# A change to a kernel

A Trainium2 kernel in raw Bass. Each change is traced through the code before it is run; then its result is given, and at the end why.

## The inputs

From the reference program:

~~~python
D_MODEL = 1024
BATCH = 1
SEQ = 512
DEPTH = 2
CTX_LEN = 256
GRID_W = 64
N_MIXERS = 2
N_A_LAYERS = (DEPTH + N_MIXERS - 1) // N_MIXERS
N_B_LAYERS = DEPTH // N_MIXERS
DN_HEADS = 8
DN_HEAD_DIM = D_MODEL // DN_HEADS
DN_INNER = DN_HEADS * DN_HEAD_DIM
DN_CONV = 5
DN_CHUNK = 64
DN_PROJ = 4 * DN_INNER + 4 * DN_HEADS
DA_HEADS = 8
DA_HEAD_DIM = D_MODEL // (2 * DA_HEADS)
DA_INNER = 2 * DA_HEADS * DA_HEAD_DIM
DA_QBLOCK = 128
ROPE_BASE = 10000.0
PEER_HEADS = 8
PEER_NKEYS = 128
PEER_NEXPERTS = PEER_NKEYS * PEER_NKEYS
PEER_DKEY = 256
PEER_TOPK = 16
PEER_TOKBLOCK = 128
PEER_V_SCALE = 0.5
ADA_SCALE = 0.5
EPS = 1e-6
kernel_name = 'hybrid_deltanet_diffattn_peer_dit'
~~~

The reference program's inputs, by name, type and shape:

~~~text
x: float32 [1, 512, 1024]
c: float32 [1, 1024]
ctx: float32 [1, 256, 1024]
c_ctx: float32 [1024]
ada_w: float32 [2, 1024, 6144]
ada_b: float32 [2, 6144]
norm1_g: float32 [2, 1024]
norm2_g: float32 [2, 1024]
dn_w_in: float32 [1, 1024, 4128]
dn_conv: float32 [1, 5, 3072]
dn_a_log: float32 [1, 2, 8]
dn_dt_bias: float32 [1, 2, 8]
dn_norm_g: float32 [1, 128]
dn_w_out: float32 [1, 1024, 1024]
da_w_qkv: float32 [1, 1024, 3072]
da_q_norm_g: float32 [1, 64]
da_k_norm_g: float32 [1, 64]
da_lambda: float32 [1, 4, 64]
da_subln_g: float32 [1, 128]
da_w_out: float32 [1, 1024, 1024]
peer_wq: float32 [2, 1024, 2048]
peer_keys: float32 [2, 8, 2, 128, 128]
peer_u: float32 [2, 16384, 1024]
peer_v: float32 [2, 16384, 1024]
~~~

## The kernel

This version passes the check below. Parts that the changes do not touch are left out, as marked.

~~~python
from contextlib import ExitStack
import math
import numpy as np
import concourse.bass as bass
from concourse import mybir
F32 = mybir.dt.float32
F32R = mybir.dt.float32r
U32 = mybir.dt.uint32
ALU = mybir.AluOpType
ACT = mybir.ActivationFunctionType
AX = mybir.AxisListType
ds = bass.ds
D = 1024
KC = D // 128
CTX, LAT = 256, 512
T = CTX + LAT
HEADS = 8
EPS = 1e-6
NCH = T // 128
NG = 16
TOPK = 16
# ... lines 22 to 29 stand in the diff
LIN0 = -8 * O_DN
# ... lines 31 to 42 left out
    same = i // 64 == j // 64
# ... lines 44 to 46 left out
    where, at, cols = {}, 0, []
# ... lines 48 to 55 left out
    row, col = (tok // 64).astype(np.float32), (tok % 64).astype(np.float32)
    ang = np.concatenate([row[:, None] * inv, col[:, None] * inv], 1).astype(np.float32)
    return np.ascontiguousarray(np.stack([np.tile(np.cos(ang).T, (4, 1)), np.tile(np.sin(ang).T, (4, 1))], 1))
def backbone(nc, io, where):
    with ExitStack() as ctx:
        sems = {}
        def sem(name):
            if name not in sems:
                sems[name] = ctx.enter_context(nc.semaphore(name))
            return sems[name]
# ... lines 66 to 69 left out
        def at(name, shape, dt=F32, place=None):
# ... lines 71 to 76 left out
        def C(name):
            return const[:, where[name]:where[name] + 128]
# ... lines 79 to 81 left out
        hT = at("hT", [128, KC, T])
        oT = at("oT", [128, KC, T], place=here())
# ... lines 84 to 97 left out
        lin = ctx.enter_context(nc.psum_tensor("lin", [128, 4, 512], F32))
        aux = ctx.enter_context(nc.psum_tensor("aux", [128, 4, 512], F32))
# ... lines 100 to 116 left out
        def Rg(a, w):
            assert a + w <= ARENA
            return arena[:, a:a + w]
# ... lines 120 to 176 left out
        qT = Rg(0, 8 * T).rearrange("p (c n) -> p c n", n=T)
        kT = Rg(8 * T, 8 * T).rearrange("p (c n) -> p c n", n=T)
        vtok = Rg(16 * T, 8 * T).rearrange("p (c n) -> p c n", n=D)
# ... lines 180 to 186 stand in the diff
        assert A0 + D + 5 * T + 256 + 2 * LAT <= ARENA
        sqa, rta = [pr[0][0], pr[0][1]], [pr[1][0], pr[1][1]]
# ... lines 189 to 195 left out
        class Steps:
            def __init__(self, eng, name):
                self.eng, self.sem, self.n = eng, sem(name), 0
            def mark(self, ins):
                ins.then_inc(self.sem, 1)
                self.n += 1
# ... lines 202 to 226 left out
        def _(sp):
            sp.dma_start(params, io["params"]).then_inc(sem("params_ready"), 16)
            sp.dma_start(const[:, :], io["const"]).then_inc(sem("const_ready"), 16)
            ada_loads(sp, 0)
            sp.dma_start(hT[:, :, :], io["x"]).then_inc(sem("x_ready"), 16)
            sp.dma_start(wab, io["w_ab"]).then_inc(sem("wab_ready"), 16)
            for i in range(8):
# ... lines 234 to 248 stand in the diff
                for i in range(8):
# ... lines 250 to 276 left out
            def peer(L, segs):
# ... lines 278 to 282 left out
                with pe.Fori(0, nt) as n:
# ... lines 284 to 289 left out
                    pe.wait_ge(sem("tk_chosen"), n + (u0 + 1))
# ... lines 291 to 298 stand in the diff
                        for q in range(nt * i // 2, nt * (i + 1) // 2):
                            pe.wait_ge(sem("gb_hot"), n * (4 * nt) + (q0 + q + 1))
                            pe.wait_ge(sem("gb_kept"), n * (4 * nt) + (q0 + q + 1))
                            for t in range(4):
                                k = 4 * (q % 4) + t
                                for j in (1, 2):
                                    last = nc.tensor.matmul(aux[:, q % 4, 128 * t:128 * t + 128], hot[0][:, k, :],
# ... lines 306 to 313 stand in the diff
                with pe.Fori(o_v, o_v + 16) as o:
# ... lines 315 to 345 left out
            pe.wait_ge(sem("ada_row"), 3 + O_DN)
# ... lines 347 to 355 left out
            for t in range(NCH):
                for kc in range(KC):
                    for k, x in enumerate((aL, aH)):
                        last = nc.tensor.matmul(aux[:, 2, 32 * t:32 * t + 32],
                                                x[:, kc, 128 * t:128 * t + 128].bitcast(F32), wab[:, kc, :],
                                                start=kc + k == 0, stop=kc + k == KC)
# ... lines 362 to 369 stand in the diff
                                 C(f"until{d}"), g_[:, :, 8 * d:8 * d + 8], start=True, stop=True)
            nc.tensor.matmul(aux[:, 3, 128:224], C("ones"), g_.rearrange("p c n -> p (c n)"),
# ... lines 372 to 379 stand in the diff
                    last = nc.tensor.matmul(out[:, h, :], lhs(h), rhs(h), start=start, stop=stop)
# ... lines 381 to 386 left out
            def delta(n, chunk):
                for hg in range(2):
# ... lines 389 to 404 left out
                            last = nc.tensor.transpose(out[:, h, :], vts[d][:, h, :], C("ident"))
# ... lines 406 to 428 left out
                            last = nc.tensor.transpose(out[:, h, :], kts[d][:, h, :], C("ident"))
# ... lines 430 to 434 left out
                    for d in range(2):
                        pe.wait_ge(sem(f"q_decayed{d}"), n * 2 + hg + 1)
                        out0, out1 = bank(d, 0), bank(d, 1)
                        for h in range(4):
                            nc.tensor.matmul(out0[:, h, :], state[2 * hg + d][:, h, :], egq[d][:, h, :],
                                             start=True, stop=False)
                            last = nc.tensor.matmul(out0[:, h, :], dl[d][:, h, :], Em[d][:, h, :],
# ... lines 442 to 464 stand in the diff
            lin_octet(O_QKV + 1, LIN1)
# ... lines 466 to 485 left out
            with pe.Fori(0, LAT // 128) as n:
# ... lines 487 to 519 stand in the diff
        def _(act):
            step = Steps(act, "act_step")
            def high(o, i):
                act.wait_ge(w_ready[i % 8], o * 16 + (16 + 16 * (i // 8) - 16 * O_DN))
                nc.scalar.copy(wH[:, i % 2, :, :], raw[:, i % 4, :, :]).then_inc(w_high, 1)
# ... lines 525 to 528 left out
            def norm(q, segs, h_count):
                t0 = segs[0][0]
                if h_count:
                    act.wait_ge(sem("h_done"), h_count)
                for kc in range(KC):
                    nc.scalar.activation(nT[:, kc, t0:T], hT[:, kc, t0:T], ACT.Square).then_inc(sem("norm_sq"), 1)
# ... lines 535 to 538 left out
                nc.scalar.activation(nrt[:, t0:T], nrt[:, t0:T], ACT.Exp, scale=-0.5).then_inc(sem("norm_root"), 1)
# ... lines 540 to 553 left out
            def peer(L, segs):
                o_wq, o_u, o_v, nt, u0, off = peer_shape(L)
                t0 = segs[0][0]
                act.dma_start(keys, io["keys"][L]).then_inc(sem("keys_ready"), 16)
# ... lines 558 to 569 left out
                with act.Fori(0, nt) as n:
                    step.restart()
                    nc.scalar.copy(qs, pqT[:, :, ds(n * 128 + t0, 128)]).then_inc(sem("tk_query"), 1)
# ... lines 573 to 578 left out
                    nc.scalar.activation(chosen[2], chosen[2], ACT.Exp).then_inc(sem("tk_exp"), 1)
                    for i in range(6, 8):
                        gelu(n, i)
                    act.wait_ge(sem("tk_turned"), n + (u0 + 1))
# ... lines 583 to 590 stand in the diff
                        gelu(n + nt, i)
                        for q in range(nt * i // 2, nt * (i + 1) // 2):
# ... lines 593 to 600 left out
                            if q % 4 == 3:
                                act.wait_ge(sem("gb_kept"), n * (4 * nt) + (q0 + q + 5))
# ... lines 603 to 610 stand in the diff
                    act.dma_start(ggate[b][:, t0:T, :].rearrange("p n c -> p (n c)"),
                                  gate_dram[ds(g, 1), :, 8 * t0:8 * T].rearrange("o p x -> (o p) x"))\
# ... lines 613 to 616 left out
                def product(c, i, ahead):
                    act.wait_ge(sem("p_mul"), c + (128 * L + 1))
                    nc.scalar.copy(prodH[:, i // 4, i % 4, t0:T], hb[i % 2][:, t0:T]).then_inc(sem("p_high"), 1)
# ... lines 620 to 643 left out
                act.sem_inc(sem("u_read"), 1)
# ... lines 645 to 651 left out
            def head_norm(base, iters, src, segs, e, sq=sq, rt=rt, split=False):
                t0 = segs[0][0]
                with act.Fori(0, iters) as n:
# ... lines 655 to 667 left out
                    for b in range(2):
                        nc.scalar.activation(rt[b][:, t0:T], rt[b][:, t0:T], ACT.Exp, scale=-0.5).then_inc(sem("hn_root"), 1)
            act.sem_inc(lin_free, 2)
            act.sem_inc(sem("ada_row"), 3)
# ... lines 672 to 678 stand in the diff
            for b in range(2):
                act.sem_inc(sem(f"gb_stored{b}"), 16)
                act.sem_inc(sem(f"h_stored{b}"), 16)
            for x in ("bank_read00", "bank_read01", "bank_read10", "bank_read11"):
                act.sem_inc(sem(x), 1)
# ... lines 684 to 693 left out
            with act.Fori(0, 3) as n:
# ... lines 695 to 700 left out
                for i in range(8):
# ... lines 702 to 705 left out
                    nc.scalar.copy(xp[b][:, 6 + CTX:6 + T], lin[:, 2 * b + 1, :]).then_inc(lin_free, 1)
# ... lines 707 to 709 left out
            for i in range(8):
# ... lines 711 to 718 stand in the diff
            step(nc.scalar.activation(a_log, a_log, ACT.Exp))
            act.wait_ge(sem("gate_abs"), 1)
            step(nc.scalar.activation(gtmp[:, 96:192], gtmp[:, 96:192], ACT.Exp, scale=-1.0))
# ... lines 722 to 724 left out
            nc.scalar.activation(kdf, kdf, ACT.Exp)
            nc.scalar.activation(dec.rearrange("p c n -> p (c n)"), aux[:, 3, 128:224], ACT.Exp)
# ... lines 727 to 734 stand in the diff
                        act.wait_ge(sem(f"diff_done{d}"), n * 2 + hg + 1)
                        nc.scalar.activation(egq[d], lin[:, 2 * d, :].rearrange("p (h n) -> p h n", n=128), ACT.Exp)\
                            .then_inc(sem(f"bank_read{d}0"), 1)
                    for d in range(2):
                        nc.scalar.activation(Em[d], Em[d], ACT.Exp).then_inc(sem(f"pair_decay{d}"), 1)
                    for d in range(2):
# ... lines 741 to 766 stand in the diff
            copy_octets(O_QKV, 1, lambda m, i: qT[:, i:i + 1, :], ONLY_LAT)
            copy_octets(O_QKV + 1, 1, lambda m, i: kT[:, i:i + 1, :], ALL)
# ... lines 769 to 775 left out
            nc.scalar.activation(lam[:, 0:2], lam[:, 0:2], ACT.Exp).then_inc(sem("lam_exp"), 1)
# ... lines 777 to 779 left out
            head_norm(32, 4, lambda n, b: one(kT, n, b), ALL, eps, sqa, rta)
            with act.Fori(0, LAT // 128) as n:
# ... lines 782 to 805 stand in the diff
            peer(1, ONLY_LAT)
        @block.gpsimd
        def _(pool):
# ... lines 809 to 815 left out
            nc.gpsimd.memset(eps, EPS).then_inc(sem("eps_ready"), 1)
# ... lines 817 to 824 stand in the diff
            nc.gpsimd.memset(oT[:, :, :], 0.0).then_inc(sem("o_zero"), 1)
            def delta(n, chunk):
                for hg in range(2):
                    for d in range(2):
                        H = slice(4 * hg, 4 * hg + 4)
                        pool.wait_ge(sem(f"state_ready{d}"), n * 2 + hg + 1)
                        nc.gpsimd.tensor_copy(gby[d], cols(g_[:, ds(chunk[d], 1), 8 * d + 4 * hg:8 * d + 4 * hg + 4]
                                              .rearrange("p o n -> p (o n)"))).then_inc(sem(f"staged{d}"), 1)
                        c = ds(chunk[d] * 128, 128)
                        nc.gpsimd.tensor_copy(kts[d], qkvT[:, 8 + 4 * hg:12 + 4 * hg, c])
                        nc.gpsimd.tensor_copy(vts[d], qkvT[:, 16 + 4 * hg:20 + 4 * hg, c]).then_inc(sem(f"staged{d}"), 1)
                    for d in range(2):
                        pool.wait_ge(sem(f"bank_read{d}0"), n * (2 * USES[0]) + hg * USES[0] + 1 + DB(0))
# ... lines 838 to 848 stand in the diff
                pool.wait_ge(sem("at_used"), n + 1)
                nc.gpsimd.tensor_copy(qst, qT[:, :, ds(n * 128 + CTX, 128)]).then_inc(sem("at_query"), 1)
            low_parts(O_DAOUT, O_END)
        @block.vector
        def _(dve):
# ... lines 854 to 871 left out
            def head_norm(base, iters, src, segs, gain, gate=None, rt=rt, sq=sq, split=False):
                t0 = segs[0][0]
                with dve.Fori(0, iters) as n:
                    step.restart()
                    for b in range(2):
# ... lines 877 to 879 left out
                        ins = V.scalar_tensor_tensor(out, x, gain(b), rt[b][:, t0:T], ALU.mult, ALU.mult)
                        if gate:
                            step(ins)
                            ins = V.tensor_tensor(out, out, gate(n, b)[:, t0:T], ALU.mult)
                        if split:
# ... lines 885 to 887 left out
                            ins = V.tensor_tensor(low, sq[b][:, t0:T], high.bitcast(F32), ALU.subtract)
# ... lines 889 to 899 left out
            for q in range(4):
                a = 48 * (q // 2) + 24 * (q % 2) + 8
                ins = V.scalar_tensor_tensor(gsc[:, q, :, :], mod[:, a:a + 8, :], 1.0, cols(norm_g[:, 8 * q:8 * q + 8], 2),
                                             ALU.add, ALU.mult)
                step(ins)
            dve.sem_inc(sem("mod_ready"), 1)
            norm(0, ALL)
            with dve.Fori(0, 3) as n:
                step.restart()
                for i in range(8):
# ... lines 910 to 915 left out
                    for k in range(1, 5):
                        ins = V.scalar_tensor_tensor(co[b][:, 0:W], xp[b][:, k:k + W], w[k], co[b][:, 0:W],
                                                     ALU.mult, ALU.add)
                        if k < 4:
# ... lines 920 to 927 stand in the diff
            step(V.tensor_tensor(x3, ab[:, :, 1, :], dt_bias.unsqueeze(1).to_broadcast([128, NCH, 16]), ALU.add))
# ... lines 929 to 938 left out
            dve.wait_ge(sem("gates_exp"), 1)
# ... lines 940 to 947 stand in the diff
            dve.wait_ge(sem("o_zero"), 1)
            for d in range(2):
                dve.sem_inc(sem(f"state_ready{d}"), 1)
            def delta(n, chunk):
                step.restart()
                for hg in range(2):
# ... lines 954 to 966 left out
                    for d in range(2):
# ... lines 968 to 972 left out
                        dve.sem_inc(sem(f"bank_read{d}1"), 1)
# ... lines 974 to 977 left out
                    for d in range(2):
                        step(TT(Tm[d], full(d, 0), heads4(C(f"level{d}_0")), ALU.mult))
                        dve.sem_inc(sem(f"bank_read{d}0"), 1)
                        TT(Tm[d], heads4(C("ident")), Tm[d], ALU.subtract).then_inc(sem(f"inverse{d}"), 1)
                    for lv in range(1, 7):
                        for d in range(2):
                            read(d, 0, TT(gby[d], full(d, 0), heads4(C(f"level{d}_{lv}")), ALU.mult))
                        for d in range(2):
# ... lines 986 to 992 left out
                            dve.sem_inc(sem(f"bank_read{d}0"), 1)
                            dve.sem_inc(sem(f"inverse{d}"), 1)
# ... lines 995 to 1003 left out
                    for d in range(2):
# ... lines 1005 to 1009 left out
# ... lines 1010 to 1024 stand in the diff
            def residual(o, segs, gate_at):
                for i in range(8):
                    dve.wait_ge(tile_done, 8 * o + i + 1 - ADA)
                    for k, (a, w) in enumerate(segs):
                        c = 0 if a == CTX else 1
                        ins = V.scalar_tensor_tensor(hT[:, i, a:a + w], lin[:, 2 * (i % 2) + k, 0:w],
                                                     mod[:, gate_at + i, c:c + 1], hT[:, i, a:a + w], ALU.mult, ALU.add)
                    step(ins)
                    dve.sem_inc(lin_free, 1)
# ... lines 1034 to 1041 stand in the diff
                with dve.Fori(0, nt) as n:
# ... lines 1043 to 1096 left out
                    step(V.reduce_sum(gsum[:, 0:8], gate3, AX.X))
# ... lines 1098 to 1105 stand in the diff
                    step.restart()
# ... lines 1107 to 1110 left out
                    for q in range(4 * nt):
                        dve.wait_ge(sem("gb_sum"), n * (4 * nt) + (q0 + q + 1))
                        for t in range(4):
                            k, c = 4 * (q % 4) + t, 4 * q + t
                            V.tensor_scalar(hot[0][:, k, :], C("iota"), bidx[:, 0, c:c + 1], None, ALU.is_equal)
                            for j, gate in ((1, bhigh[:, c:c + 1].bitcast(F32)), (2, bidx[:, 3, c:c + 1])):
                                last = V.tensor_scalar(hot[j][:, k, :], C("iota"), bidx[:, 1, c:c + 1], gate,
                                                       ALU.is_equal, ALU.mult)
# ... lines 1119 to 1126 stand in the diff
                        .then_inc(sem("p_mul"), 1)
# ... lines 1128 to 1166 left out
                dve.wait_ge(lin_free, 16 * (o_v + 16) + offv + 2)
# ... lines 1168 to 1175 stand in the diff
            V.reduce_sum(lam[:, 0:2], lamv[:, :, 0, :], AX.X).then_inc(sem("lam_sums"), 1)
# ... lines 1177 to 1195 left out
            with dve.Fori(0, LAT // 128) as n:
                step.restart()
                def maxima(h):
# ... lines 1199 to 1232 stand in the diff
    from concourse import bacc
# ... lines 1234 to 1247 left out
    weights = np.concatenate(parts, 0)
# ... lines 1249 to 1270 left out
    io = {k: nc.dram_tensor(f"in_{k}", v.shape, F32, kind="ExternalInput").ap() for k, v in arrays.items()}
    io["out"] = nc.dram_tensor("out_0", (128, KC, LAT), F32, kind="ExternalOutput").ap()
# ... lines 1273 to 1276 left out
~~~

## The check

Each version is built for the chip and then run in the instruction-level simulator with its race detector on. The run must end, and the outputs must be finite and agree with the reference within bounds. A version can fail by a data race, a semaphore race, a deadlock, NaN or inf, wrong values, a read of memory that it has not written, or a refusal by the build. The simulator fills memory that was never written with NaN and refuses most reads of bytes that still belong to an earlier tile. The race detector takes semaphore waits and drains, with what follows from them, as order. Queue order serves between TensorE's matmuls and transposes, except in the row-tile case below; on another engine it does not order a compute instruction's write after an earlier compute instruction's read, whatever the distance. It also counts as data races, when nothing orders them, two engines on one PSUM bank and 32-partition quadrant, reads included; two matmuls from different row tiles of one tiling mode into one bank and quadrant; and two Pool instructions in which different Q7 cores both read or both write the same 16 partitions, the cores being counted from each operand's start partition. A wait on an engine's compute instruction covers its earlier compute instructions. Most reads of SBUF or PSUM bytes last written under another tensor's name are refused, padding included.

## Change 1, to the kernel above

~~~diff
--- before.py
+++ after.py
@@ -22,8 +22,6 @@
 LAMBDA_INIT = 0.8 - 0.6 * math.exp(-0.3)
 ALL = [(0, CTX), (CTX, LAT)]
 ONLY_LAT = [(CTX, LAT)]
-STOP = 99
-SKIP_DELTA = 0
 O_ADA, O_DN, O_DNOUT, O_WQ0, O_U0, O_V0, O_QKV, O_DAOUT, O_WQ1, O_U1, O_V1, O_END = (
     0, 12, 16, 17, 19, 35, 51, 54, 55, 57, 73, 89)
 ADA = 8 * O_DN
@@ -180,7 +178,9 @@
         A0 = 24 * T
         qst = Rg(A0, D).rearrange("p (c n) -> p c n", n=128)
         pr = [[Rg(A0 + D + (2 * b + c) * T, T) for c in range(2)] for b in range(2)]
-        wtt = [Rg(A0 + D + 4 * T, T).rearrange("p (c n) -> p c n", n=128)] * 2
+        wtt = Rg(A0 + D + 4 * T, T).rearrange("p (c n) -> p c n", n=128)
+        at_scores = [x[:, 0:3, :].rearrange("p b n -> p (b n)") for x in (aux, lin)]
+        at_turn = [aux[:, 3, :], lin[:, 3, :]]
         lamv = Rg(A0 + D + 5 * T, 256).rearrange("p (a b n) -> p a b n", a=2, b=2)
         rope = Rg(A0 + D + 5 * T + 256, 2 * LAT).rearrange("p (a n) -> p a n", a=2)
         rtmp = [[Rg(A0 + D + (2 * b + c) * T, LAT) for c in range(2)] for b in range(2)]
@@ -234,15 +234,14 @@
                 if i >= 4:
                     sp.wait_ge(raw_used, i - 3)
                 sp.dma_start(raw[:, i % 4, :, :], io["weights"][ADA + i]).then_inc(w_ready[i], 16)
-            with sp.Fori(O_DN + 1, LAST_OCTET) as o:
+            with sp.Fori(O_DN + 1, O_END) as o:
                 for i in range(8):
                     sp.wait_ge(raw_used, o * 8 + (i - 3 - ADA))
                     sp.dma_start(raw[:, i % 4, :, :], io["weights"][ds(o * 8 + i, 1), :, :, :].rearrange("o p k n -> (o p) k n"))\
                         .then_inc(w_ready[i], 16)
-            if STOP > 50:
-                sp.wait_ge(sem("h_done"), H_END)
-                sp.dma_start(io["out"], hT[:, :, CTX:T]).then_inc(sem("out_done"), 16)
-                sp.wait_ge(sem("out_done"), 16)
+            sp.wait_ge(sem("h_done"), 4)
+            sp.dma_start(io["out"], hT[:, :, CTX:T]).then_inc(sem("out_done"), 16)
+            sp.wait_ge(sem("out_done"), 16)
         @block.tensor
         def _(pe):
             def octet(o, tile):
@@ -291,8 +290,6 @@
                     for k in range(3):
                         last = nc.tensor.transpose(aux[:, 0, 128 * k:128 * k + 128], chosen[k], C("ident"))
                     last.then_inc(sem("tk_turned"), 1)
-                if STOP <= 5:
-                    return
                 q0 = 32 * u0
                 with pe.Fori(0, 8) as n:
                     def quads(i):
@@ -306,8 +303,6 @@
                                                             hot[j][:, k, :], start=j == 1, stop=j == 2)
                             last.then_inc(sem("gb_sum"), 1)
                     lin_octet(n + (o_u + nt), off, segs, quads)
-                if STOP <= 6:
-                    return
                 with pe.Fori(o_u + nt + 8, o_v) as o:
                     lin_octet(o, off, segs)
                 offv = LINV1 if L else LINV0
@@ -362,8 +357,6 @@
             last.then_inc(sem("gate_sum"), 1)
             with pe.Fori(O_DN, O_DN + 4) as o:
                 lin_octet(o, LIN0)
-            if STOP <= 1:
-                return
             pe.wait_ge(sem("gate_ready"), 1)
             for d in range(2):
                 nc.tensor.matmul(aux[:, 3, 0:96].rearrange("p (c n) -> p c n", n=16)[:, :, 8 * d:8 * d + 8],
@@ -372,8 +365,6 @@
                              start=True, stop=True).then_inc(sem("gate_tot"), 1)
             pe.wait_ge(sem("gates_done"), 1)
             head_norm(0, 8, C("ones"), ALL)
-            if STOP <= 2:
-                return
             P = [[lin[:, 2 * d + k, :].rearrange("p (h n) -> p h n", n=128) for k in range(2)] for d in range(2)]
             def each(out, lhs, rhs, start=True, stop=True, op=None):
                 for h in range(4):
@@ -442,23 +433,16 @@
                                                     start=False, stop=True)
                         full(d, 0, last)
                         full(d, 1, each(out1, lambda h: kts[d][:, h, :], lambda h: dl[d][:, h, :]))
-            if not SKIP_DELTA:
-                with pe.Fori(0, 2) as n:
-                    delta(n, [n, pe.snap(n * (-1) + 1)])
-                with pe.Fori(2, NCH) as n:
-                    delta(n, [n, pe.snap(n * (-1) + 7)])
-            if STOP <= 3:
-                return
+            with pe.Fori(0, 2) as n:
+                delta(n, [n, pe.snap(n * (-1) + 1)])
+            with pe.Fori(2, NCH) as n:
+                delta(n, [n, pe.snap(n * (-1) + 7)])
             pe.wait_ge(sem("delta_done"), 1)
             head_norm(16, 4, C("mean128"), ALL, sq2)
             pe.wait_ge(sem("hn_out"), 2 + 24)
             lin_octet(O_DNOUT, LIN0)
-            if STOP <= 4:
-                return
             norm(1, ALL)
             peer(0, ALL)
-            if STOP <= 7:
-                return
             norm(2, ALL)
             pe.wait_ge(sem("norm_done"), 48)
             lin_octet(O_QKV, LIN1, ONLY_LAT)
@@ -487,33 +471,33 @@
                 pe.wait_ge(sem("at_query"), n + 1)
                 def scores(h):
                     pe.wait_ge(sem("at_exp"), n * 8 + (h + 1))
-                    for c in range(2):
-                        for k in range(2):
-                            last = nc.tensor.matmul(aux[:, 2 * c + k, 0:T // 2], qst[64 * c:64 * c + 64, h, :],
-                                                    kT[64 * c:64 * c + 64, h, k * T // 2:(k + 1) * T // 2],
-                                                    start=True, stop=True)
+                    for c, k0, k1 in ((0, 512, T), (0, 0, 512), (1, 1024 - T, T), (1, 0, 1024 - T)):
+                        if c == 1 and k0 == 0:
+                            pe.wait_ge(sem("at_shared"), n * 8 + (h + 1))
+                        last = nc.tensor.matmul(at_scores[h % 2][:, T * c + k0:T * c + k1], qst[64 * c:64 * c + 64, h, :],
+                                                kT[64 * c:64 * c + 64, h, k0:k1], start=True, stop=True)
+                        if k0 == 512:
+                            last.then_inc(sem("at_shared"), 1)
                     last.then_inc(sem("at_scores"), 1)
                 scores(0)
+                scores(1)
                 for h in range(8):
-                    if h < 7:
-                        scores(h + 1)
                     pe.wait_ge(sem("at_weights"), n * 8 + (h + 1))
+                    pe.wait_ge(sem("at_kept"), n * 8 + (h + 1))
+                    for j in range(NCH):
+                        last = nc.tensor.transpose(at_turn[j // 3][:, (j % 3) * 128:(j % 3) * 128 + 128],
+                                                   pr[h % 2][0][:, 128 * j:128 * j + 128], C("ident"))
+                    last.then_inc(sem("at_turn"), 1)
+                    if h < 6:
+                        scores(h + 2)
                     pe.wait_ge(sem("at_turned"), n * 8 + (h + 1))
                     for j in range(NCH):
-                        last = nc.tensor.transpose(lin[:, j // 3, (j % 3) * 128:(j % 3) * 128 + 128],
-                                                   pr[h % 2][0][:, 128 * j:128 * j + 128], C("ident"))
-                    last.then_inc(sem("at_turn"), 1)
-                    pe.wait_ge(sem("at_turned"), n * 8 + (h + 2))
-                    pe.wait_ge(sem("at_kept"), n * 8 + (h + 1))
-                    for j in range(NCH):
-                        last = nc.tensor.matmul(lin[:, 2, 0:128], vtok[:, j, 128 * h:128 * h + 128], wtt[h % 2][:, j, :],
+                        last = nc.tensor.matmul(at_turn[0][:, 0:128], vtok[:, j, 128 * h:128 * h + 128], wtt[:, j, :],
                                                 start=j == 0, stop=j == NCH - 1)
                     last.then_inc(sem("at_out"), 1)
             head_norm(40, 4, C("mean128"), ONLY_LAT, sqa)
             pe.wait_ge(sem("hn_out"), 2 + 48)
             lin_octet(O_DAOUT, LIN1, ONLY_LAT)
-            if STOP <= 8:
-                return
             norm(3, ONLY_LAT)
             peer(1, ONLY_LAT)
         @block.scalar
@@ -583,8 +567,6 @@
                     step(nc.scalar.copy(idx[:, :, ds(n * 128, 128)], aux[:, 0, 0:384].rearrange("p (k n) -> p k n", k=3)))
                 step.restart()
                 act.sem_inc(sem("idx_ready"), 1)
-                if STOP <= 5:
-                    return
                 q0 = 32 * u0
                 with act.Fori(0, 8) as n:
                     for i in range(8):
@@ -603,8 +585,6 @@
                                 act.dma_start(gate_dram[:, :, ds(n * (128 * nt) + (8 * TB * m + 8 * t0), 8 * TB)]
                                               .rearrange("g p x -> p g x"),
                                               stage[b].rearrange("p (g x) -> p g x", g=NG)).then_inc(sem(f"gb_stored{b}"), 16)
-                if STOP <= 6:
-                    return
                 for b in range(2):
                     act.wait_ge(sem(f"gb_stored{b}"), 16 * (4 * (u0 + nt) + 1))
                 def load_gates(g, b):
@@ -672,7 +652,8 @@
             for x in ("conv_done", "silu_done", "hn_sum", "hn_root", "hn_out"):
                 act.sem_inc(sem(x), 2)
             act.sem_inc(sem("rope_done"), 2)
-            for x in ("at_exp", "at_turned", "at_kept", "at_used"):
+            act.sem_inc(sem("at_exp"), 2)
+            for x in ("at_kept", "at_used"):
                 act.sem_inc(sem(x), 1)
             act.sem_inc(sem("gb_kept"), 4)
             act.sem_inc(sem("gb_sum"), 4)
@@ -711,8 +692,6 @@
                 used(O_DN + 3, i)
                 nc.scalar.activation(zT[:, i, 0:CTX], lin[:, 2 * (i % 2), 0:CTX], ACT.Silu)
                 nc.scalar.activation(zT[:, i, CTX:T], lin[:, 2 * (i % 2) + 1, :], ACT.Silu).then_inc(lin_free, 1)
-            if STOP <= 1:
-                return
             act.wait_ge(sem("gate_sum"), 1)
             ab = aux[:, 2, 0:192].rearrange("p (c k n) -> p c k n", c=NCH, k=2)
             nc.scalar.activation(beta, ab[:, :, 0, :], ACT.Sigmoid).then_inc(sem("beta_ready"), 1)
@@ -727,8 +706,6 @@
             nc.scalar.activation(negE, negG, ACT.Exp, scale=-1.0).then_inc(sem("gates_exp"), 1)
             act.wait_ge(sem("gates_done"), 1)
             head_norm(0, 8, lambda n, b: qkvT[:, ds(n + 8 * b, 1), :].rearrange("p o n -> p (o n)"), ALL, eps)
-            if STOP <= 2:
-                return
             def delta(n, chunk):
                 for hg in range(2):
                     for d in range(2):
@@ -741,26 +718,19 @@
                         act.wait_ge(sem(f"bank_full{d}0"), n * (2 * USES[0]) + hg * USES[0] + 2)
                         nc.scalar.copy(vt[d], lin[:, 2 * d, :].rearrange("p (h n) -> p h n", n=128))\
                             .then_inc(sem(f"bank_read{d}0"), 1)
-            if not SKIP_DELTA:
-                with act.Fori(0, 2) as n:
-                    delta(n, [n, act.snap(n * (-1) + 1)])
-                with act.Fori(2, NCH) as n:
-                    delta(n, [n, act.snap(n * (-1) + 7)])
-            if STOP <= 3:
-                return
+            with act.Fori(0, 2) as n:
+                delta(n, [n, act.snap(n * (-1) + 1)])
+            with act.Fori(2, NCH) as n:
+                delta(n, [n, act.snap(n * (-1) + 7)])
             act.wait_ge(sem("delta_done"), 1)
             act.dma_start(hT[:, :, :], io["x"]).then_inc(sem("x_ready"), 16)
             head_norm(16, 4, lambda n, b: oT[:, ds(n * 2 + b, 1), :].rearrange("p o n -> p (o n)"), ALL, eps, sq2, rt2, True)
             for i in range(8):
                 used(O_DNOUT, i)
-            if STOP <= 4:
-                return
             step.restart()
             norm(1, ALL, 1)
             act.wait_ge(sem("norm_done"), 32)
             peer(0, ALL)
-            if STOP <= 7:
-                return
             norm(2, ALL, 2)
             act.dma_start(rope, io["rope"]).then_inc(sem("rope_ready"), 16)
             act.dma_start(lamv.rearrange("p a b n -> p (a b n)"), io["lambdas"]).then_inc(sem("lambdas_ready"), 16)
@@ -782,24 +752,23 @@
                 def exps(h):
                     act.wait_ge(sem("at_max"), n * 8 + (h + 1))
                     for c in range(2):
-                        last = nc.scalar.activation(pr[h % 2][c].rearrange("p (k n) -> p k n", k=2),
-                                                    aux[:, 2 * c:2 * c + 2, 0:T // 2], ACT.Exp,
+                        last = nc.scalar.activation(pr[h % 2][c], at_scores[h % 2][:, T * c:T * c + T], ACT.Exp,
                                                     bias=mx[:, 4 * (h % 2) + 2 + c:4 * (h % 2) + 3 + c],
                                                     accum_out=mx[:, 8 + 4 * (h % 2) + c:9 + 4 * (h % 2) + c])
                     last.then_inc(sem("at_exp"), 1)
                 exps(0)
+                exps(1)
                 for h in range(8):
                     act.wait_ge(sem("at_turn"), n * 8 + (h + 1))
-                    nc.scalar.copy(wtt[h % 2].rearrange("p (k t) n -> p k (t n)", k=2), lin[:, 0:2, 0:384])\
-                        .then_inc(sem("at_turned"), 1)
-                    if h < 7:
-                        exps(h + 1)
+                    for k in range(2):
+                        last = nc.scalar.copy(wtt[:, 3 * k:3 * k + 3, :].rearrange("p t n -> p (t n)"), at_turn[k][:, 0:384])
+                    last.then_inc(sem("at_turned"), 1)
+                    if h < 6:
+                        exps(h + 2)
             act.wait_ge(sem("at_kept"), 33)
             head_norm(40, 4, lambda n, b: one(oT, n, b), ONLY_LAT, eps, sqa, rta, True)
             for i in range(8):
                 used(O_DAOUT, i)
-            if STOP <= 8:
-                return
             step.restart()
             norm(3, ONLY_LAT, 3)
             act.wait_ge(sem("norm_done"), 64)
@@ -817,8 +786,6 @@
             pool.wait_ge(sem("norm_scaled"), 8)
             nc.gpsimd.memset(hflat[:, 0:2 * XPW], 0.0).then_inc(sem("pads_ready"), 1)
             low_parts(O_DN, O_DNOUT)
-            if STOP <= 2:
-                return
             pool.wait_ge(sem("hn_out"), 2 + 16)
             for x in state:
                 nc.gpsimd.memset(x, 0.0).then_inc(sem("state_zero"), 1)
@@ -838,11 +805,10 @@
                         c = ds(chunk[d] * 128, 128)
                         nc.gpsimd.tensor_tensor(egq[d], egq[d], qkvT[:, 4 * hg:4 * hg + 4, c], ALU.mult)\
                             .then_inc(sem(f"q_decayed{d}"), 1)
-            if not SKIP_DELTA:
-                with pool.Fori(0, 2) as n:
-                    delta(n, [n, pool.snap(n * (-1) + 1)])
-                with pool.Fori(2, NCH) as n:
-                    delta(n, [n, pool.snap(n * (-1) + 7)])
+            with pool.Fori(0, 2) as n:
+                delta(n, [n, pool.snap(n * (-1) + 1)])
+            with pool.Fori(2, NCH) as n:
+                delta(n, [n, pool.snap(n * (-1) + 7)])
             low_parts(O_DNOUT, O_DAOUT)
             with pool.Fori(0, LAT // 128) as n:
                 pool.wait_ge(sem("rope_done"), 18)
@@ -920,8 +886,6 @@
                             step(ins)
                     ins.then_inc(sem("conv_done"), 1)
             step.restart()
-            if STOP <= 1:
-                return
             dve.wait_ge(sem("beta_ready"), 1)
             ab = aux[:, 2, 0:192].rearrange("p (c k n) -> p c k n", c=NCH, k=2)
             x3 = gtmp[:, 0:96].rearrange("p (c n) -> p c n", n=16)
@@ -940,8 +904,6 @@
             V.tensor_scalar(negE, negE, -1.0, None, ALU.mult).then_inc(sem("gates_done"), 1)
             head_norm(0, 8, lambda n, b: qkvT[:, ds(n + 8 * b, 1), :].rearrange("p o n -> p (o n)"), ALL,
                       lambda b: 128 ** -0.5 if b == 0 else 1.0)
-            if STOP <= 2:
-                return
             P = [[lin[:, 2 * d + k, :].rearrange("p (h n) -> p h n", n=128) for k in range(2)] for d in range(2)]
             TT = V.tensor_tensor
             dve.wait_ge(sem("state_zero"), 4)
@@ -1010,15 +972,12 @@
                         dve.sem_inc(sem(f"bank_read{d}1"), 1)
                         dve.sem_inc(sem(f"state_ready{d}"), 1)
                     assert [use[d][k] for d in range(2) for k in range(2)] == [USES[0], USES[1]] * 2, use
-            if not SKIP_DELTA:
-                with dve.Fori(0, 2) as n:
-                    delta(n, [n, dve.snap(n * (-1) + 1)])
-                with dve.Fori(2, NCH) as n:
-                    delta(n, [n, dve.snap(n * (-1) + 7)])
+            with dve.Fori(0, 2) as n:
+                delta(n, [n, dve.snap(n * (-1) + 1)])
+            with dve.Fori(2, NCH) as n:
+                delta(n, [n, dve.snap(n * (-1) + 7)])
             step.restart()
             dve.sem_inc(sem("delta_done"), 1)
-            if STOP <= 3:
-                return
             head_norm(16, 4, lambda n, b: oT[:, ds(n * 2 + b, 1), :].rearrange("p o n -> p (o n)"), ALL,
                       lambda b: dn_g, lambda n, b: zT[:, ds(n * 2 + b, 1), :].rearrange("p o n -> p (o n)"),
                       rt2, sq2, True)
@@ -1034,8 +993,6 @@
                 dve.sem_inc(sem("h_done"), 1)
             dve.wait_ge(sem("x_ready"), 32)
             residual(O_DNOUT, ALL, 16)
-            if STOP <= 4:
-                return
             def peer(L, segs):
                 o_wq, o_u, o_v, nt, u0, off = peer_shape(L)
                 t0 = segs[0][0]
@@ -1098,8 +1055,6 @@
                     step(V.reciprocal(gsum[:, 0:8], gsum[:, 0:8]))
                     TT(gate3, gate3, cols(gsum[:, 0:8], 16), ALU.mult).then_inc(sem("tk_chosen"), 1)
                 step.restart()
-                if STOP <= 5:
-                    return
                 q0 = 32 * u0
                 dve.wait_ge(sem("idx_ready"), L + 1)
                 with dve.Fori(0, 8) as n:
@@ -1119,8 +1074,6 @@
                         last.then_inc(sem("gb_hot"), 1)
                     dve.wait_ge(sem("gb_hot"), n * (4 * nt) + (q0 + 4 * nt))
                 step.restart()
-                if STOP <= 6:
-                    return
                 def multiply(v4, i, b):
                     dve.wait_ge(sem(f"hb_ready{i % 2}"), v4 * 64 + 16 * (64 * L + i // 2 + 1))
                     TT(hb[i % 2][:, t0:T], hb[i % 2][:, t0:T], ggate[b][:, t0:T, i % 8], ALU.mult)\
@@ -1168,8 +1121,6 @@
                 dve.sem_inc(sem("h_done"), 1)
             norm(1, ALL)
             peer(0, ALL)
-            if STOP <= 7:
-                return
             norm(2, ALL)
             dve.wait_ge(sem("lambdas_ready"), 16)
             step(TT(lamv[:, :, 0, :], lamv[:, :, 0, :], lamv[:, :, 1, :], ALU.mult))
@@ -1199,34 +1150,35 @@
                     dve.wait_ge(sem("at_scores"), n * 8 + (h + 1))
                     m = mx[:, 4 * (h % 2):4 * (h % 2) + 4]
                     for c in range(2):
-                        step.mark(V.tensor_reduce(m[:, c:c + 1], aux[:, 2 * c:2 * c + 2, 0:T // 2], AX.XY, ALU.max))
+                        step.mark(V.tensor_reduce(m[:, c:c + 1], at_scores[h % 2][:, T * c:T * c + T], AX.X, ALU.max))
                     step.wait()
                     V.tensor_scalar(m[:, 2:4], m[:, 0:2], -1.0, None, ALU.mult).then_inc(sem("at_max"), 1)
-                maxima(0)
-                for h in range(8):
-                    dve.wait_ge(sem("at_exp"), n * 8 + (h + 2))
+                def weights(h):
+                    dve.wait_ge(sem("at_exp"), n * 8 + (h + 3))
                     z = mx[:, 8 + 4 * (h % 2):12 + 4 * (h % 2)]
                     step(V.reciprocal(z[:, 2:4], z[:, 0:2]))
                     step(TT(z[:, 3:4], z[:, 3:4], lam[:, 2:3], ALU.mult))
                     step(V.tensor_scalar(pr[h % 2][1], pr[h % 2][1], z[:, 3:4], None, ALU.mult))
                     V.scalar_tensor_tensor(pr[h % 2][0], pr[h % 2][0], z[:, 2:3], pr[h % 2][1], ALU.mult, ALU.subtract)\
                         .then_inc(sem("at_weights"), 1)
+                maxima(0)
+                maxima(1)
+                weights(0)
+                for h in range(8):
                     if h < 7:
-                        maxima(h + 1)
+                        weights(h + 1)
+                    if h < 6:
+                        maxima(h + 2)
                     dve.wait_ge(sem("at_out"), n * 8 + (h + 1))
-                    V.tensor_copy(oT[:, h, ds(n * 128 + CTX, 128)], lin[:, 2, 0:128]).then_inc(sem("at_kept"), 1)
+                    V.tensor_copy(oT[:, h, ds(n * 128 + CTX, 128)], at_turn[0][:, 0:128]).then_inc(sem("at_kept"), 1)
                 dve.sem_inc(sem("at_used"), 1)
             step.restart()
             dve.wait_ge(sem("at_kept"), 33)
             head_norm(40, 4, lambda n, b: one(oT, n, b), ONLY_LAT, lambda b: da_sg, None, rta, sqa, True)
             residual(O_DAOUT, ONLY_LAT, 64)
-            if STOP <= 8:
-                return
             norm(3, ONLY_LAT)
             peer(1, ONLY_LAT)
 USES = [17, 10]
-H_END = 4
-LAST_OCTET = O_END
 def DB(k):
     return 1
 def kernel(**inputs):
~~~

### Trace

1. Hunks in order.
- `STOP` and `SKIP_DELTA` are deleted, with every guarded return; `LAST_OCTET` becomes `O_END` and `H_END` becomes 4.
- Arena: `wtt` is one view instead of a list of two. `at_scores` is banks 0-2 of `aux` and of `lin`, flat; `at_turn` is bank 3 of each.
- PE: the score split, the new semaphore `at_shared`, scores two heads ahead, transposes into `at_turn`, output into `at_turn[0]`.
- ACT: `at_exp` is seeded with 2 and `at_turned` is no longer seeded; `exps` runs two ahead; two copies fill `wtt`.
- Pool: only guards go.
- DVE: `maxima` reads flat scores, `weights(h)` is split out and runs one ahead, and `at_kept` copies from `at_turn[0]`.

2. Do the removed guards alter control flow? With `STOP = 99` each `STOP <= k` was false, and `STOP > 50` and `not SKIP_DELTA` were true. The delta loops run as before and the output DMA still waits for `h_done` 4. The left-out lines cannot be searched for a leftover use of these names.

3. Shapes. T = 768, so two maps take 1536 columns = 3 banks of 512. The four matmuls write:
- (0,512,768): columns 512-767, bank 1, first half.
- (0,0,512): bank 0.
- (1,256,768): columns 1024-1535, bank 2.
- (1,0,256): columns 768-1023, bank 1, second half.

None crosses a bank and the widest is 512, the limit. All key columns 0-767 are covered for each c. The old `wtt` list held the same bytes twice, so no arena space changes.

4. Do two row tiles meet in bank 1? c = 0 uses partitions 0-63 and c = 1 uses 64-127, so queue order does not serve. The first matmul increments `at_shared` (k0 == 512 only). Before (1,0,256), PE waits for `n * 8 + (h + 1)`. Each `scores` call gives one increment: n=0,h=0 waits 1 after 1; n=0,h=5 waits 6 after 6; n=3,h=7 waits 32 after 32. The wait needs exactly the increment just attached to the bank 1 matmul. Banks 0 and 2 each see one row tile within a head.

5. Does the second `start=True` in bank 1 damage the first half? The Trainium skill's PSUM page says that first_mm clears bits over the bank and leaves data. Neither half accumulates afterwards, so the c = 0 values stay readable.

6. Can `scores(h+2)` overwrite live scores? `at_exp` starts at 2. `scores(0)` and `scores(1)` need 1 and 2. `scores(2)` needs 3, meaning `exps(0)` done; `scores(7)` needs 8, meaning `exps(5)`. At n=1, `scores(0)` needs 9 (exps(6) of n=0) and `scores(1)` needs 10 (exps(7)). `exps(h)` itself waited for `at_max`, so DVE's reads of those banks are over too. This also orders bank 1 across row tiles from head h to h+2.

7. `scores(1)` now writes `lin` early at n=0. Who last read it? Q and K evacuations are `copy_octets` on ACT, ahead of `head_norm(32, ...)`. PE first waits `at_query`; Pool gives it after `rope_done` 18, which comes after normalized q and k. The normalization needs ACT's `hn_root`, so ACT's earlier reads are covered. The V evacuation and the rope lines are left out; what is printed places the missing ACT lines ahead of that `head_norm`.

8. Bank 3 traffic. For head h, PE waits `at_weights` and `at_kept >= n*8+h+1`. The seed of 1 means output h-1 has been copied; at n=1,h=0 the value 9 means all eight heads of n=0. Transposes fill three 128-column slots in `aux` bank 3 and three in `lin` bank 3. ACT waits `at_turn`, copies both, and increments `at_turned` on the second, which covers the first. PE waits `at_turned >= n*8+h+1`, right with seed 0, and writes the output over `at_turn[0]`. DVE reads it after `at_out`. `lin` bank 3 was last read by ACT's copy h-1, waited for before output h-1. Scores use banks 0-2 only, so no two engines share a bank unordered.

9. `wtt` is single. Can ACT's copy for h+1 overtake output matmuls for h? The copy waits `at_turn` h+1, whose transpose stands after those matmuls on PE; waiting for it covers them. The slices 3k..3k+2 match `j // 3`, `j % 3`.

10. `pr[h%2]`: `exps(h+2)` is issued after ACT's wait for `at_turn` h. That increment follows PE's read of `pr[..][0]` and, through `at_weights`, DVE's accesses to both halves. For the next n, `exps(0)` follows the wait on head 7. At n=0 the rope temporaries alias `pr`, and `at_max` lies behind `at_query`, hence behind `rope_done`.

11. Statistics in `mx`. `maxima(h+2)` rewrites `m` after `at_scores` h+2, which sits behind `exps(h)`; ACT's bias reads are done, and DVE's own read of `m[:, 0:2]` is ordered through `at_max`. `weights(h)` waits for `n*8+h+3` = seed 2 plus exps(h). Its write of `z[:, 2:4]` follows the read two heads earlier through at_weights, transposes, `exps` and `at_exp`. Inside it, each dependent pair has a `step`.

12. Deadlock by hand. DVE: maxima 0, maxima 1, weights 0, weights 1, maxima 2, then out 0. PE: scores 0, 1, transposes 0 (weights 0), scores 2 (exps 0 done), then `at_turned` 1. ACT: exps 0, 1, copy 0, then exps 2 on maxima 2. DVE's maxima 2 needs scores 2, issued before PE's `at_turned` wait, so no cycle forms. Middle, h=3: weights 4 needs exps 4, issued by ACT after copy 2 with maxima 4 given at DVE's h=2. Last: weights 7 at h=6 needs exps 7, which ACT issues at h=5; at h=7 only the output remains.

13. Loop end. `at_kept` reaches 1+32 = 33, as both waits ask. `at_used` follows DVE's wait for output 7, after every read of `qst` by scores. The final `head_norm(40)` reuses `pr` and PSUM behind `at_kept` 33 on ACT and DVE.

14. Operand rules: flat PSUM views stay on ACT, DVE and PE; Pool touches none. `AX.X` fits the two-dimensional view, and its contents are the 768 scores of one map.

15. Weighing: no printed line leaves a race, a cycle or a wrong value. The riskiest access is the bank 1 half written by the second row tile, closed by `pe.wait_ge(sem("at_shared"), n * 8 + (h + 1))`; next is the early write of `lin` by `scores(1)`, closed by `at_query`. The forecast is a pass, with small doubt over left-out lines.

Verdict before the run: it passes the check (chance of passing: 88 in 100).

### Result

The version passed the check.

## Why change 1 passed

A near version failed with a data race:

~~~text
PsumBankConflict: PSUM bank conflict (core 0): PE WRITE(aux) and the earlier PE WRITE(aux) both use PSUM bank 5, partitions 0-31, and nothing orders them: the earlier instruction is PE instruction #21567 and engine PE is only synchronized with PE instructions through #21565. PSUM collision: two Tensor Engine matmuls from different row tiles (stationary operands at SBUF partitions 0 and 64, tiling mode 64x128) write the same PSUM bank quadrant (partitions 0-127 and 0-127) without ordering. The PE array runs different row tiles of one tiling mode concurrently; on trn2 this is NRT error 1004 (PSUM_COLLISION) at 4 or more fp32 columns per matmul and silently wrong sums at 1-2 columns.
[cut]
~~~

From that version to this one (the hunks that bear on the fault; 25 others are left out):

~~~diff
--- before.py
+++ after.py
@@ -490,7 +472,11 @@
                 def scores(h):
                     pe.wait_ge(sem("at_exp"), n * 8 + (h + 1))
-                    for c, k0, k1 in ((0, 0, 512), (0, 512, T), (1, 0, 1024 - T), (1, 1024 - T, T)):
+                    for c, k0, k1 in ((0, 512, T), (0, 0, 512), (1, 1024 - T, T), (1, 0, 1024 - T)):
+                        if c == 1 and k0 == 0:
+                            pe.wait_ge(sem("at_shared"), n * 8 + (h + 1))
                         last = nc.tensor.matmul(at_scores[h % 2][:, T * c + k0:T * c + k1], qst[64 * c:64 * c + 64, h, :],
                                                 kT[64 * c:64 * c + 64, h, k0:k1], start=True, stop=True)
+                        if k0 == 512:
+                            last.then_inc(sem("at_shared"), 1)
                     last.then_inc(sem("at_scores"), 1)
                 scores(0)
~~~

The easiest place to break is the middle bank of each score tensor. With T = 768, `at_scores[h % 2][:, T * c + k0:T * c + k1]` puts columns 512-767 of c = 0 and columns 768-1023 of c = 1 in one 2 KiB bank. `qst[64 * c:64 * c + 64, h, :]` starts at partition 0 for one and 64 for the other, so these are two row tiles. TensorE queue order does not serve across row tiles of one tiling mode in one bank and quadrant; the check's rules, the message and the Trainium skill's PSUM page agree.

Here (0, 512, T) increments `at_shared`, and (1, 0, 1024 - T) is issued only after `pe.wait_ge(sem("at_shared"), n * 8 + (h + 1))`. One increment per head makes that count exact.

The near version issued (0, 512, T) directly before (1, 0, 1024 - T) with no wait. Its message names two PE writes of `aux`, from partitions 0 and 64, in bank 5. That is likely bank 1 of `aux`, since `lin` is allocated just before with four banks. The earlier write is #21567, while PE is synchronized only through #21565.

The new order also puts the two matmuls for the outer banks between increment and waiting matmul; (0, 0, 512) in bank 0 and (1, 1024 - T, T) in bank 2 share no bank with each other or with the middle pair. It is the wait that orders the middle pair. The deleted `STOP` guards are inert.

On a chip. No chip run of this version is shown, and a pass in the simulator leaves that open.

The trace in hindsight. The forecast was right. Step 4 decided it: it found the two row tiles in bank 1 and closed them with the `at_shared` wait. Recounted: head 5 of n = 0 waits for 6 and head 7 of n = 3 for 32, each equal to the increments so far. Step 6 closes the same bank between heads h and h + 2: with the seed of 2, `scores(7)` needs 8, which is `exps(5)`. Step 7 rested partly on left-out lines for the last readers of `lin`, and step 2 could not search left-out lines for the deleted names. The pass settles both for the check, as it does the deadlock walk of step 12.

To carry over. When matmul outputs are packed so that a PSUM bank and quadrant is shared by matmuls of one tiling mode with operands starting at partitions 0 and 64, map each output to its bank and look for a semaphore wait or an explicit drain between the two row tiles, both within one head and when the buffer is reused.
